# A change to a kernel

A Trainium2 kernel in raw Bass. Each change is traced through the code before it is run; then its result is given, and at the end why.

## The inputs

From the reference program:

~~~python
D_MODEL = 1024
BATCH = 1
SEQ = 256
DEPTH = 2
HEAD_DIM = 64
ROPE_DIM = HEAD_DIM // 4
ROPE_THETA = 500000.0
NORM_EPS = 1e-6
NEG_INF = -1e30
FORCE_SCORE = 1e6
NSA_HEADS = 8
NSA_KV_GROUPS = 2
NSA_HPG = NSA_HEADS // NSA_KV_GROUPS
CMP_LEN = 32
CMP_STRIDE = 16
SLC_BLOCK = 64
SLC_TOPK = 16
WINDOW = 512
FOX_HEADS = 8
Q_BLOCK = 128
SLC_SUB = 32
NSA_Q = NSA_HEADS * HEAD_DIM
NSA_KV = NSA_KV_GROUPS * HEAD_DIM
NSA_GATES = 3 * NSA_HEADS
FOX_W = FOX_HEADS * HEAD_DIM
A_SPLITS = (NSA_Q, NSA_KV, NSA_KV, NSA_KV, NSA_KV, NSA_KV, NSA_KV, NSA_GATES, FOX_W, FOX_W, FOX_W, FOX_HEADS)
IN_A_WIDTH = sum(A_SPLITS)
MIX_A_WIDTH = NSA_Q + FOX_W
GLA_HEADS = 4
GLA_DK = D_MODEL // 2
GLA_DV = D_MODEL
GLA_DK_HEAD = GLA_DK // GLA_HEADS
GLA_DV_HEAD = GLA_DV // GLA_HEADS
GLA_RANK = 16
GLA_TAU = 16.0
GLA_CHUNK = 64
C_SPLITS = (GLA_DK, GLA_DK, GLA_DV, GLA_DV, GLA_RANK)
IN_C_WIDTH = sum(C_SPLITS)
D_FF = ((8 * D_MODEL // 3 + 127) // 128) * 128
N_EXPERTS = 8
TOP_K = 2
~~~

The reference program's inputs, by name, type and shape:

~~~text
x: float32 [1, 256, 1024]
a_norm: float32 [1, 1024]
a_w_in: float32 [1, 1024, 2848]
a_q_norm: float32 [1, 64]
a_k_norm: float32 [1, 64]
a_pe_k: float32 [1, 32, 64]
a_pe_v: float32 [1, 32, 64]
a_cmp_k_w1: float32 [1, 2048, 64]
a_cmp_k_w2: float32 [1, 64, 64]
a_cmp_v_w1: float32 [1, 2048, 64]
a_cmp_v_w2: float32 [1, 64, 64]
a_gate_bias: float32 [1, 24]
a_fox_q_norm: float32 [1, 64]
a_fox_k_norm: float32 [1, 64]
a_fox_f_bias: float32 [1, 8]
a_w_out: float32 [1, 1024, 1024]
f_norm: float32 [1, 1024]
f_w_gate: float32 [1, 1024, 2816]
f_w_up: float32 [1, 1024, 2816]
f_w_down: float32 [1, 2816, 1024]
c_norm: float32 [1, 1024]
c_w_in: float32 [1, 1024, 3088]
c_w_a2: float32 [1, 16, 512]
c_b_a: float32 [1, 512]
c_o_norm: float32 [1, 256]
c_w_out: float32 [1, 1024, 1024]
m_norm: float32 [1, 1024]
m_router: float32 [1, 1024, 8]
m_w_gate: float32 [1, 8, 1024, 2816]
m_w_up: float32 [1, 8, 1024, 2816]
m_w_down: float32 [1, 8, 2816, 1024]
~~~

## The kernel

This version passes the check below. Parts that the changes do not touch are left out, as marked.

~~~python
from contextlib import ExitStack
import concourse.bass as bass
import numpy as np
from concourse import mybir
F32 = mybir.dt.float32
F32R = mybir.dt.float32r
BF16 = mybir.dt.bfloat16
I32 = mybir.dt.int32
U32 = mybir.dt.uint32
ALU = mybir.AluOpType
ACT = mybir.ActivationFunctionType
AX = mybir.AxisListType
P = 128
SEQ, DM = 256, 1024
NT = SEQ // P
NK = DM // P
HD = 64
NH = 8
NG = 2
# ... lines 20 to 22 left out
DFF = 2816
CH = 256
NCH = DFF // CH
BLK = 512
UB = 4
RAW = 6
SPLIT = 3
NE = 8
# ... lines 31 to 33 left out
GH = 4
GB = 8
GE = 32
NGE = P // GE
NED = NGE - 1 + GE // GB - 1
A_IN_CG, C_IN_CG = 6, 6
U_A_IN = 0
U_A_OUT = U_A_IN + A_IN_CG * NK // UB
U_FFN = U_A_OUT + 2 * NK // UB
CHUNK_UNITS = (NK + 4) // UB
U_C_IN = U_FFN + NCH * CHUNK_UNITS
U_C_OUT = U_C_IN + C_IN_CG * NK // UB
U_MOE = U_C_OUT + 2 * NK // UB
EXP_UNITS = NCH * CHUNK_UNITS
# ... lines 48 to 51 left out
FRONT_WIDTH = {1: 288}
C_ID, C_TRI, C_ONES, C_IOTA, C_BD = 0, 128, 256, 384, 512
# ... lines 54 to 61 left out
C_FOLD = C_REP + 2 * P
C_END = C_FOLD + NE
R_QN, R_KN, R_FQ, R_FK, R_ON, R_GB, R_FB = 0, 64, 128, 192, 256, 512, 536
R_NORM = 544
# ... lines 66 to 69 left out
R_END = R_PE + 2 * 16
# ... lines 71 to 110 left out
def trunk(nc, x_d, w_d, const_d, mask_d, small_d, comp_d, wa2_d, out_d):
    ctx = ExitStack()
    with ctx:
        def sb(name, shape, dt=F32):
            return ctx.enter_context(nc.sbuf_tensor(name, shape, dt))
        def sem(name):
            return ctx.enter_context(nc.semaphore(name))
# ... lines 118 to 121 left out
        hn = sb("hn", [P, NT, DM])
        hT_hi = sb("hT_hi", [P, NK, SEQ], F32R)
        hT_lo = sb("hT_lo", [P, NK, SEQ], F32R)
        sw = sb("sw", [P, 384], F32R)
        cst = sb("cst", [P, C_END])
        msk_bits = sb("msk_bits", [P, 1024 + P], mybir.dt.uint16)
        msk = msk_bits[:, :].bitcast(BF16)
        sml = sb("sml", [P, R_END])
        wa2 = sb("wa2", [32, 512])
        ss = sb("ss", [P, NT])
        rstd = sb("rstd", [P, NT])
        mhalf = sb("mhalf", [P, 32])
        esc = sb("esc", [P, 2, 512])
        oss = sb("oss", [P, NT * GH])
# ... lines 136 to 141 stand in the diff
            def __init__(self):
                self.at = 0
# ... lines 144 to 152 left out
        ident = cst[:, C_ID:C_ID + P]
# ... lines 154 to 159 left out
        bank = [ctx.enter_context(nc.psum_tensor(f"bank{i}", [P, 512], F32)) for i in range(8)]
# ... lines 161 to 205 left out
        kt = cg_(NED * NT * 512).rearrange("p (i t n) -> p i t n", i=NED, t=NT)
        qt = cg_(2 * NT * 512).rearrange("p (i t n) -> p i t n", i=2, t=NT)
        a1T = cg_(SEQ)
        roots, root_diag = esc[:, 0, 0:SEQ], esc[:, 1, 0:SEQ]
# ... lines 210 to 215 left out
        def before_edge(a_, i):
            block_, width = (P, (i + 1) * GE) if i < NGE - 1 else (GE, (i - NGE + 2) * GB)
# ... lines 218 to 250 left out
        cur = cf(4).rearrange("p (w t) -> p w t", w=2)
        over = cf(2 * NE).rearrange("p (w n) -> p w n", w=2)
# ... lines 253 to 260 stand in the diff
            gate_e fox_z fox_l fox_lf cum aug headT_psum headT foxT_psum foxT cmp_s cmp_d cmp_e cmp_p
            cmp_pT_psum cmp_pT cmp_o scores rowmax probs probsT_psum probsT pv o_done gu silu hact h2T_psum
            h2T a1 a1_sb z zb absz soft decay gla_qk gla_vr prod_zero kt_zero diag_arg diag_exp prod diag
            k_arg k_exp kt q_arg q_exp qt cross att far_arg far_exp far_ops far_psum far_sb gla_o gla_ss
            gla_rstd mixed first_rows logitsT_psum logitsT logits gap gap_exp picked rank route disp
# ... lines 266 to 271 stand in the diff
        for br in range(3):
            for t in range(NT):
# ... lines 274 to 287 left out
        def pos_d(c, drain):
            return EXP_UNITS - NCH + c if drain and c >= NCH - 2 else 3 * c + 6
# ... lines 290 to 297 left out
        def _(sp):
            def fetch(u):
# ... lines 300 to 310 stand in the diff
            for u in range(3, RAW):
                fetch(u)
            def stream(first, last, hole):
                with sp.Fori(first, last) as it:
                    for s_ in range(RAW):
                        sp.wait_ge(S["w_lo"], (it - 1) * RAW + s_ + 1)
                        sp.dma_start(raw[:, s_, :, :], w_d[bass.ds(it * RAW + (s_ + hole), 1), :, :]
                                     .rearrange("a p (b n) -> p (a b) n", b=UB)).then_inc(s_loaded[s_], 16)
            def single(u):
                sp.wait_ge(S["w_lo"], u - RAW + 1)
# ... lines 321 to 328 left out
            sp.wait_ge(S["route"], 1)
            n_over = sp.value_load(ovi[0:1, 0:1], min_val=0, max_val=OVER_ROUNDS)
            with sp.Fori(0, OVER_ROUNDS) as r:
                with sp.If(n_over > r):
                    who = sp.value_load(ovi[0:1, bass.ds(r + 1, 1)], min_val=0, max_val=NE - 1)
                    for i, at in enumerate(EXP_ORDER):
                        sp.wait_ge(S["w_lo"], r * EXP_UNITS + (U_END + max(0, i - RAW + 1)))
                        sl = (U_END + i) % RAW
                        sp.dma_start(raw[:, sl, :, :],
                                     w_d[bass.ds(who * EXP_UNITS + (U_MOE + at), 1), :, :]
                                     .rearrange("a p (b n) -> p (a b) n", b=UB)).then_inc(s_loaded[sl], 16)
            for t in range(NT):
                sp.wait_ge(S["x_ready"], n_over * 4 + (X_MOE + 4 * NE - 2 * (NT - 1 - t)))
                sp.dma_start(out_d[t * P:(t + 1) * P, :], x[:, t, :]).then_inc(S["out"], 16)
            sp.wait_ge(S["out"], NT * 16)
        @block.gpsimd
        def _(pool):
# ... lines 346 to 355 left out
            def norm(n):
                pool.wait_ge(S["ss"], NT * (n + 1))
                inv_root(rstd[:], ss[:], DM, NT, "rstd")
            norm(0)
            for i, n in enumerate((8, 16, 16, 16)):
                pool.wait_ge(S["head_ss"], i + 1)
                inv_root(hrs[:, i, 0:n], hss[:, i, 0:n], HD, n, "head_rstd")
# ... lines 363 to 372 stand in the diff
                pool.wait_ge(S["gla_ss"], GH * (t + 1))
                inv_root(ors[:, t * GH:(t + 1) * GH], oss[:, t * GH:(t + 1) * GH], 256, GH, "gla_rstd")
            norm(3)
        @block.tensor
        def _(pe):
            mm = nc.tensor.matmul
            def mm3(out_, a_hi, a_lo, b_hi, b_lo, start, stop):
# ... lines 380 to 402 stand in the diff
                return last
# ... lines 404 to 414 stand in the diff
                    for t in range(NT):
                        last = mm3(bank[banks[t]][:, 0:width], hT_hi[:, k, t * P:(t + 1) * P],
                                   hT_lo[:, k, t * P:(t + 1) * P], w_h[:, 0:width], w_l[:, 0:width],
# ... lines 418 to 430 stand in the diff
            for v in range(2):
                for g in range(NG):
                    for t in range(NT):
                        last = nc.tensor.transpose(bank[v][0:HD, (g * NT + t) * P:(g * NT + t + 1) * P],
# ... lines 435 to 440 stand in the diff
                for j in range(16):
                    last = mm(bank[2][0:HD, v * 32:v * 32 + 30], cw1[:, v, j, :],
# ... lines 443 to 525 left out
            def turn(u):
# ... lines 527 to 533 left out
            def pv(u):
# ... lines 535 to 537 left out
                if u == 0 or seq_of(u - 1) != sq_:
                    pe.wait_ge(S["o_done"], sq_ + 1)
# ... lines 540 to 553 left out
            for u in range(AU):
                if u + 2 < AU:
                    qk(u + 2)
                turn(u)
# ... lines 558 to 567 stand in the diff
                if t == 0:
# ... lines 569 to 577 stand in the diff
                    last.then_inc(S["units_used"], 1)
                elif half:
                    last.then_inc(S["gu"], 1)
            def hidden_T(i):
                pe.wait_ge(S["hact"], i + 1)
                if i:
                    pe.wait_ge(S["h2T"], i)
                for j in range(2):
                    last = nc.tensor.transpose(bank[2][:, j * P:(j + 1) * P], hact[:, i % 2, j * P:(j + 1) * P], ident)
                last.then_inc(S["h2T_psum"], 1)
            def down(i):
                c, t = steps[i]
                u = U_FFN + dense_d(c)
                if t == 0:
                    pe.wait_ge(S["w_lo"], u + 1)
# ... lines 593 to 598 left out
                if t == 1:
                    last.then_inc(S["units_used"], 1)
                elif c == NCH - 1:
                    last.then_inc(S["first_rows"], 1)
# ... lines 603 to 618 stand in the diff
                pe.wait_ge(S["root_diag"], 1)
                for t in range(NT):
                    last = mm(bank[7][:, t * P:(t + 1) * P], ones, root_diag[:, t * P:(t + 1) * P], start=True, stop=True)
                last.then_inc(S["roots_psum"], 1)
            def channels(cg, b0):
                for k in range(NK):
# ... lines 625 to 627 left out
                    if b % UB == 0:
                        pe.wait_ge(S["w_lo"], U_C_IN + b // UB + 1)
                    w_h, w_l = block_at(U_C_IN, b)
# ... lines 631 to 634 left out
                    if b % UB == UB - 1:
                        last.then_inc(S["units_used"], 1)
# ... lines 637 to 655 left out
            def cross(t):
                if t:
                    pe.wait_ge(S["att"], t)
                for h in range(GH):
                    hs = slice(h * P, (h + 1) * P)
                    for i in range(1, NGE):
                        at = h * P + i * GE
# ... lines 663 to 673 left out
            pe.wait_ge(S["kt"], 1)
# ... lines 675 to 685 left out
            for t in range(NT):
# ... lines 687 to 689 left out
                for h in range(GH):
# ... lines 691 to 693 left out
                    if t == 1:
                        last = mm(o, far[:, h * P:(h + 1) * P], gv[:, 0, h * 256:(h + 1) * 256],
# ... lines 696 to 706 stand in the diff
            for t in range(NT):
                last = mm(bank[4][:, SEQ + t * 8:SEQ + t * 8 + 8], hact[0:16, 0, t * P:(t + 1) * P],
                          cst[0:16, C_FOLD:C_FOLD + NE], start=True, stop=True)
# ... lines 710 to 821 left out
            expert(NE - 1, U_MOE + (NE - 1) * EXP_UNITS, 1, drain=True)
# ... lines 823 to 825 left out
                    expert(e, U_END, 0, fresh=True, drain=True, second=True)
# ... lines 827 to 862 stand in the diff
            for cg in range(A_IN_CG):
                split(2 * cg + 4)
                w = FRONT_WIDTH.get(cg, BLK)
                act.wait_ge(S["units_used"], 2 * (cg + 1))
# ... lines 867 to 871 left out
                if cg == 2:
                    act.wait_ge(S["hid_in"], 1)
                    A(gel[0:HD, 1, 0:60], gel[0:HD, 2, 0:60], ACT.Tanh, scale=0.7978845608028654).then_inc(S["tanh"], 1)
                    act.wait_ge(S["gate_z"], 1)
                    A(gat, gat, ACT.Exp, scale=-1.0).then_inc(S["gate_e"], 1)
                    act.wait_ge(S["fox_z"], 1)
                    A(fz[:, 2, :], fz[:, 1, :], ACT.Exp, scale=-1.0).then_inc(S["act_chain"], 1)
                    act.wait_ge(S["act_chain"], 1)
                    A(fz[:, 3, :], fz[:, 2, :], ACT.Ln, bias=1.0).then_inc(S["fox_l"], 1)
# ... lines 881 to 886 left out
            A(sc, sc, ACT.Exp, scale=HD ** -0.5).then_inc(S["cmp_e"], 1)
            for i in range(8):
                w, t, half = i // 4, i // 2 % 2, i % 2
                act.wait_ge(S["foxT_psum"], i + 1)
                dst = (fqT, fkT)[w]
                nc.scalar.copy(dst[0:66, half * 4:half * 4 + 4, t * P:(t + 1) * P],
                               bank[i % 4][0:66, :].rearrange("p (h n) -> p h n", h=4)).then_inc(S["foxT"], 1)
            for u in range(AU):
# ... lines 895 to 899 left out
                for j in range(n):
                    last = A(pbuf[:, u % 2, j * kw:(j + 1) * kw], bank[SCORE_BANKS[u % 3]][:, j * kw:(j + 1) * kw], ACT.Exp,
# ... lines 902 to 912 stand in the diff
            for i, (c, t) in enumerate(steps):
                freed = U_FFN + dense_g(c, 0) + 1
                if t:
                    split(freed + 2)
                    act.wait_ge(S["units_used"], freed + 1)
# ... lines 918 to 934 stand in the diff
            split(U_C_IN + 3)
            split(U_C_IN + 4)
            act.wait_ge(S["absz"], 1)
            A(ge, ge, ACT.Exp, scale=-1.0).then_inc(S["act_chain"], 1)
            act.wait_ge(S["act_chain"], 2)
            A(ge, ge, ACT.Ln, bias=1.0).then_inc(S["soft"], 1)
            split(U_C_IN + 5)
            split(U_C_IN + 6)
            def vr(cg):
                act.wait_ge(S["units_used"], U_C_IN + 2 * (cg + 1))
                half = cg % 2
                for t in range(NT):
                    dst = (gv if cg < 4 else gr)[:, t, half * BLK:(half + 1) * BLK]
# ... lines 948 to 950 left out
                    A(dst, b[:, :], ACT.Copy if cg < 4 else ACT.Silu, scale=rstd[:, t:t + 1]).then_inc(S["gla_vr"], 1)
# ... lines 952 to 963 left out
            for i in range(2):
                act.wait_ge(S["q_arg"], i + 1)
                qv = q_view(i)
                A(qv, qv, ACT.Exp).then_inc(S["q_exp"], 1)
            for i in range(NED):
                act.wait_ge(S["k_arg"], i + 1)
                kv = k_view(i)
                A(kv, kv, ACT.Exp).then_inc(S["k_exp"], 1)
# ... lines 972 to 975 left out
            A(kbar, kbar, ACT.Exp).then_inc(S["far_exp"], 1)
            A(qbar, gb[:, 1, :], ACT.Exp).then_inc(S["far_exp"], 1)
# ... lines 978 to 981 left out
            nc.scalar.copy(far, bank[0][:, :]).then_inc(S["far_sb"], 1)
            act.wait_ge(S["prod"], NT * GB)
            for i in range(NT * GH):
                act.wait_ge(S["gla_o"], i // 2 + 1)
                if i >= 2:
                    act.wait_ge(S["gla_ss"], i - 1)
# ... lines 988 to 998 stand in the diff
            split(U_MOE + 2)
            act.wait_ge(S["gap"], 1)
            A(ee, ee, ACT.Exp).then_inc(S["gap_exp"], 1)
            def gathered_rows(e):
                for half in range(2):
                    act.wait_ge(S["rows_psum"], (e + 1) * 2 + (half + 1))
                    nc.scalar.copy(hn[:, 0, half * BLK:(half + 1) * BLK], bank[6 + half][:, :]).then_inc(S["rows"], 1)
            def gathered(e, par, half):
                act.wait_ge(S["xg_tmp"], (e + 1) * 2 + (half + 1))
                nc.scalar.copy(hT_hi[:, half * 4:half * 4 + 4, par * P:(par + 1) * P],
                               esc[:, half, :].rearrange("p (k n) -> p k n", k=4)).then_inc(S["xg_hi"], 1)
            def final_sums(e, used):
                act.wait_ge(S["units_used"], used)
# ... lines 1012 to 1014 left out
            def expert(e, base, par, loads, fresh=False, drain=False, second=False):
                def split_unit(pos):
# ... lines 1017 to 1020 left out
                    act.wait_ge(S["units_used"],
# ... lines 1022 to 1070 left out
        def _(dve):
# ... lines 1072 to 1077 left out
            def bc(ap, axis, n):
                a = ap.unsqueeze(axis)
                shape = list(a.shape)
                shape[axis] = n
                return a.to_broadcast(shape)
            def split(u):
# ... lines 1084 to 1126 stand in the diff
                s3 = sq[:, 0:n * HD].rearrange("p (r d) -> p r d", d=HD).rearrange("p (t h) d -> p t h d", t=NT)
                link(V.tensor_tensor(s3, src, src, ALU.mult))
                V.tensor_reduce(hss[:, which, 0:n], sq[:, 0:n * HD].rearrange("p (r d) -> p r d", d=HD), AX.X, ALU.add)\
# ... lines 1130 to 1138 left out
            def rope(v, tab, nh, ra, rb):
                link(V.tensor_tensor(ra, v[:, :, :, 0:16], bc(tab[:, :, 0:16], 2, nh), ALU.mult))
                V.tensor_tensor(rb[:, :, :, 0:8], v[:, :, :, 8:16], bc(tab[:, :, 16:24], 2, nh), ALU.mult)
                link(V.tensor_tensor(rb[:, :, :, 8:16], v[:, :, :, 0:8], bc(tab[:, :, 24:32], 2, nh), ALU.mult))
# ... lines 1143 to 1151 stand in the diff
                V.tensor_tensor(parts[:, :, 1, :], src, parts[:, :, 0, :].bitcast(F32), ALU.subtract)\
                 .then_inc(S["sw_lo"], 1)
            for v in range(2):
                dve.wait_ge(S["kc_psum"], v + 1)
                src = bank[v][0:HD, :].rearrange("p (g n) -> p g n", g=NG)
                V.tensor_copy(kc2[0:HD, v, :, :], src).then_inc(S["kc"], 1)
                V.tensor_copy(kc2[HD:P, v, :, 0:SEQ - 1], src[:, :, 1:SEQ]).then_inc(S["kc"], 1)
            dve.wait_ge(S["kc"], 4)
            for v in range(2):
                for g in range(NG):
                    first = kc2[:, v, g, :].rearrange("p (m j w) -> p j m w", j=8, w=2)[:, :, :, 0]
                    pe_ = sml[:, R_PE + 16 * v:R_PE + 16 * (v + 1)]
# ... lines 1164 to 1169 stand in the diff
            split(6)
            link(head_scale(keys, 4, 0, R_KN, keys, 1))
# ... lines 1172 to 1174 left out
            V.tensor_tensor(gat.rearrange("p (t n) -> p t n", t=NT), proj[1][:, :, 256:280],
                            bc(sml[:, R_GB:R_GB + 24], 1, NT), ALU.add).then_inc(S["gate_z"], 1)
# ... lines 1177 to 1283 left out
            def take(q):
# ... lines 1285 to 1288 left out
                if br == 2:
                    V.tensor_tensor(heads(oacc[:, t, 512:1024]), o, bc(fac[:, q, :], 2, HD), ALU.mult)\
                     .then_inc(S["o_done"], 1)
# ... lines 1292 to 1294 left out
                V.tensor_tensor(oacc[:, t, 0:512], oacc[:, t, 0:512], tmpo, ALU.add).then_inc(S["o_done"], 1)
            rowmax(0)
            rowmax(1)
            for u in range(AU):
# ... lines 1299 to 1302 left out
                    dve.wait_ge(S["pv"], u - 1)
                V.tensor_copy(ptb[:, u % 2, :], bank[2 + u % 2][:, :]).then_inc(S["probsT"], 1)
# ... lines 1305 to 1312 stand in the diff
            def h2_lower(i):
                dve.wait_ge(S["h2_hi"], i + 1)
                V.tensor_tensor(h2_lo[:, i % 2, :], bank[2][:, 0:CH], h2_hi[:, i % 2, :].bitcast(F32), ALU.subtract)\
                 .then_inc(S["h2T"], 1)
            for i, (c, t) in enumerate(steps):
                freed = U_FFN + dense_g(c, 0) + 1
                if t:
                    split(freed + 2)
# ... lines 1321 to 1341 stand in the diff
            dve.wait_ge(S["a1"], 1)
            dve.wait_ge(S["roots"], 1)
            V.tensor_tensor(a1T[0:32, :], bank[6][0:32, 0:SEQ], roots[0:32, :], ALU.mult).then_inc(S["a1_sb"], 1)
# ... lines 1345 to 1355 left out
            dve.wait_ge(S["units_used"], U_C_IN + 2)
# ... lines 1357 to 1452 left out
            for i in range(NED):
                if i + 2 < NED:
                    k_arg(i + 2)
                if i < 2:
                    dve.wait_ge(S["q_exp"], i + 1)
                    width = (GE, GB)[i]
# ... lines 1459 to 1469 left out
            V.tensor_tensor(kbar.rearrange("p (h n) -> p h n", h=GH),
                            gb[:, 0, :].rearrange("p (h n) -> p h n", h=GH)[:, :, P - 1:P].to_broadcast([P, GH, P]),
                            gb[:, 0, :].rearrange("p (h n) -> p h n", h=GH), ALU.subtract).then_inc(S["far_arg"], 1)
# ... lines 1473 to 1481 left out
            for i in range(NT * GH):
                t, h = i // GH, i % GH
                dve.wait_ge(S["gla_rstd"], t + 1)
                dve.wait_ge(S["gla_o"], 3 + h // 2)
                b = bank[GLA_BANKS[i // 2]]
# ... lines 1487 to 1495 stand in the diff
                V.scalar_tensor_tensor(hn_lo[:, t, :], x[:, t, :], rstd[:, t:t + 1], hn_hi[:, t, :].bitcast(F32),
                                       ALU.mult, ALU.subtract).then_inc(S["hn_lo"], 1)
# ... lines 1498 to 1508 left out
            V.tensor_tensor(ee, mx[:, :, 1], mx[:, :, 0], ALU.subtract).then_inc(S["gap"], 1)
# ... lines 1510 to 1513 left out
            V.tensor_tensor(picked, oh[:, 0, :, :], oh[:, 1, :, :], ALU.add).then_inc(S["picked"], 1)
# ... lines 1515 to 1551 left out
            def gathered(e, half):
                dve.wait_ge(S["xg_psum"], (e + 1) * 2 + (half + 1))
                gc = R_NORM + NK * 3 + 4 * half
# ... lines 1555 to 1557 left out
            def gathered_lower(e, par, half):
                at = (slice(None), slice(half * 4, half * 4 + 4), slice(par * P, (par + 1) * P))
# ... lines 1560 to 1568 left out
            def scattered(e, quarters, banks=SCATTER_BANKS):
                for i in quarters:
                    t, half = i // 2, i % 2
                    dve.wait_ge(S["scat"], e * 4 + (i + 1))
                    xs = x[:, t, half * BLK:(half + 1) * BLK]
                    V.tensor_tensor(xs, xs, bank[banks[i]][:, :], ALU.add).then_inc(S["x_ready"], 1)
# ... lines 1575 to 1635 left out
def pack_blocks(w):
    rows, cols = w.shape
# ... lines 1638 to 1654 left out
def layout(inp):
# ... lines 1656 to 1670 left out
    for e in range(NE):
        blocks = pack_ffn(a(inp["m_w_gate"])[0, e], a(inp["m_w_up"])[0, e], a(inp["m_w_down"])[0, e])
        units = blocks.reshape(NCH, CHUNK_UNITS, UB, P, BLK).transpose(0, 1, 3, 2, 4).reshape(NCH, CHUNK_UNITS, P, -1)
        at = U_MOE + e * EXP_UNITS
# ... lines 1675 to 1677 left out
    for at, name in ((R_QN, "a_q_norm"), (R_KN, "a_k_norm"), (R_FQ, "a_fox_q_norm"), (R_FK, "a_fox_k_norm"),
                     (R_ON, "c_o_norm"), (R_GB, "a_gate_bias"), (R_FB, "a_fox_f_bias")):
# ... lines 1680 to 1690 left out
        comp[:, 1024 * v:1024 * (v + 1)] = a(inp[f"a_cmp_{c}_w1"])[0].reshape(16, P, HD).transpose(1, 0, 2).reshape(P, -1)
        comp[0:HD, 2048 + HD * v:2048 + HD * (v + 1)] = a(inp[f"a_cmp_{c}_w2"])[0]
# ... lines 1693 to 1702 stand in the diff
SCORE_BANKS = (0, 1, 6)
# ... lines 1704 to 1714 left out
~~~

## The check

Each version is built for the chip and then run in the instruction-level simulator with its race detector on. The run must end, and the outputs must be finite and agree with the reference within bounds. A version can fail by a data race, a semaphore race, a deadlock, NaN or inf, wrong values, a read of memory that it has not written, or a refusal by the build. The simulator fills memory that was never written with NaN and refuses most reads of bytes that still belong to an earlier tile. The race detector takes semaphore waits and drains, with what follows from them, as order. Queue order serves between TensorE's matmuls and transposes, except in the row-tile case below; on another engine it does not order a compute instruction's write after an earlier compute instruction's read, whatever the distance. It also counts as data races, when nothing orders them, two engines on one PSUM bank and 32-partition quadrant, reads included; two matmuls from different row tiles of one tiling mode into one bank and quadrant; and two Pool instructions in which different Q7 cores both read or both write the same 16 partitions, the cores being counted from each operand's start partition. A wait on an engine's compute instruction covers its earlier compute instructions. Most reads of SBUF or PSUM bytes last written under another tensor's name are refused, padding included.

## Change 1, to the kernel above

~~~diff
--- before.py
+++ after.py
@@ -136,6 +136,7 @@
         ors = sb("ors", [P, NT * GH])
         mxi = sb("mxi", [P, 2, 8], U32)
         ovi = sb("ovi", [1, 4], I32)
+        ctx.enter_context(nc.sbuf_tensor("line_pad", [P, 8], F32))
         arena_ctx = ExitStack()
         arena = arena_ctx.enter_context(nc.sbuf_tensor("arena", [P, ARENA], F32))
         class Carve:
@@ -253,8 +254,8 @@
         osel = cf(OVER_ROUNDS * NE).rearrange("p (r n) -> p r n", r=OVER_ROUNDS)
         ovt = cf(NT * OVER_ROUNDS * NE).rearrange("p (t r n) -> p t r n", t=NT, r=OVER_ROUNDS)
         ovf = cf(4)
-        NAMES = """x_in const_in late_in w_hi w_lo units_used x_ready ss rstd root_diag roots_psum roots
-            tmp hT_psum hT_hi hT sw_hi sw_lo
+        NAMES = """x_in x_in1 ident_in gain_in const_in tile0 late_in w_hi w_lo units_used x_ready ss rstd root_diag roots_psum roots
+            hT_psum hT_hi hT sw_hi sw_lo
             dve_chain act_chain pool_chain
             hn_lo hn_hi y_hi xg_tmp xg_hi h2_hi m_h2_hi proj kc_psum kc blk hid hid_in tanh gelu cmp2
             cmp2_sb kcmp_ss kcmp_rstd kcmp kcmpT_psum kcmpT vrep vbd head_ss head_rstd head_done gate_z
@@ -266,6 +267,10 @@
             combT_psum combT rows_psum rows xg_psum xg cur m_silu m_hact m_h2T_psum m_h2T ysb scat out""".split()
         S = {n: sem(n) for n in NAMES}
         s_loaded = [sem(f"loaded{i}") for i in range(RAW)]
+        def turned_before(g):
+            return sum(NT * NK if j in GAINED else NT * 2 for j in range(g))
+        def turned_at(g, t, k):
+            return turned_before(g) + (t * NK + k + 1 if g in GAINED else t * 2 + k // 4 + 1)
         def loads_before(slot_, u):
             return len(range(slot_, u, RAW))
         att_units = []
@@ -300,11 +305,14 @@
                 hole = sum(u >= at for at in HOLES)
                 sp.dma_start(raw[:, u % RAW, :, :], w_d[u + hole, :, :].rearrange("p (b n) -> p b n", b=UB))\
                   .then_inc(s_loaded[u % RAW], 16)
-            sp.dma_start(x[:, :, :], x_d.rearrange("(t p) n -> p t n", p=P)).then_inc(S["x_in"], 16)
-            for dst, src in ((cst[:, :], const_d[:, :]), (sml[:, :], small_d[:, :])):
-                sp.dma_start(dst, src).then_inc(S["const_in"], 16)
-            for u in range(3):
-                fetch(u)
+            sp.dma_start(x[:, 0, :], x_d[0:P, :]).then_inc(S["x_in"], 16)
+            sp.dma_start(cst[:, C_ID:C_ID + P], const_d[:, C_ID:C_ID + P]).then_inc(S["ident_in"], 16)
+            sp.dma_start(sml[:, :], small_d[:, :]).then_inc(S["gain_in"], 16)
+            fetch(0)
+            sp.dma_start(x[:, 1, :], x_d[P:2 * P, :]).then_inc(S["x_in1"], 16)
+            fetch(1)
+            sp.dma_start(cst[:, C_ID + P:C_END], const_d[:, C_ID + P:C_END]).then_inc(S["const_in"], 16)
+            fetch(2)
             for dst, src in ((arena[:, scr0:scr0 + 2176], comp_d[:, :]), (msk_bits[:, :], mask_d[:, :]),
                              (wa2[:, :], wa2_d[:, :])):
                 sp.dma_start(dst, src).then_inc(S["late_in"], 16)
@@ -363,10 +371,10 @@
                 if i == 1:
                     pool.wait_ge(S["kcmp_ss"], 1)
                     inv_root(hrs[0:30, 4, 0:1], hss[0:30, 4, 0:1], HD, 1, "kcmp_rstd")
+            pool.wait_ge(S["x_ready"], 4)
+            nc.gpsimd.memset(kt, 0.0).then_inc(S["kt_zero"], 1)
             norm(1)
             norm(2)
-            pool.wait_ge(S["x_ready"], 8)
-            nc.gpsimd.memset(kt, 0.0).then_inc(S["kt_zero"], 1)
             pool.wait_ge(S["decay"], 1)
             nc.gpsimd.memset(prod, 0.0).then_inc(S["prod_zero"], 1)
             for t in range(NT):
@@ -380,23 +388,23 @@
                 mm(out_, a_hi, b_hi, start=start, stop=False)
                 mm(out_, a_hi, b_lo, start=False, stop=False)
                 return mm(out_, a_lo, b_hi, start=False, stop=stop)
-            def transposes(src, ready):
-                for i in range(4):
-                    half, t = i // 2, i % 2
-                    ready(i)
+            def transposes(src, g, t, ready):
+                for half in range(2):
+                    ready(half)
                     for j in range(4):
                         k = half * 4 + j
-                        last = nc.tensor.transpose(bank[i][:, j * P:(j + 1) * P], src[:, t, k * P:(k + 1) * P], ident)
+                        last = nc.tensor.transpose(bank[TURN_BANKS[g][t][half]][:, j * P:(j + 1) * P],
+                                                   src[:, t, k * P:(k + 1) * P], ident)
                     last.then_inc(S["hT_psum"], 1)
-            def turned_k(g, k):
-                if k % 4 == 0:
-                    pe.wait_ge(S["hT"], 4 * g + 2 + k // 2)
+            def turned_k(g, t, k):
+                if g in GAINED or k % 4 == 0:
+                    pe.wait_ge(S["hT"], turned_at(g, t, k))
             def keep_busy(n, b):
                 for _ in range(n):
                     mm(bank[b][:, :], mident, msk[:, 0:512], start=True, stop=True)
             def small_products(g, parts, dst):
                 for k in range(NK):
-                    turned_k(g, k)
+                    turned_k(g, 1, k)
                     w = parts[:, k, :, :].rearrange("p w n -> p (w n)")
                     mm(dst, w, hT_hi[:, k, :], start=(k == 0), stop=False)
                     last = mm(dst, w, hT_lo[:, k, :], start=False, stop=(k == NK - 1))
@@ -404,11 +412,9 @@
             def block_at(u0, b):
                 u = u0 + b // UB
                 return whi[:, u % SPLIT, b % UB, :], wlo[:, u % SPLIT, b % UB, :]
-            def group(u0, cg, banks, width=BLK, turn=None):
+            def group(u0, cg, banks, width=BLK):
                 for k in range(NK):
                     b = cg * NK + k
-                    if turn is not None:
-                        turned_k(turn, k)
                     if b % UB == 0:
                         pe.wait_ge(S["w_lo"], u0 + b // UB + 1)
                     w_h, w_l = block_at(u0, b)
@@ -418,13 +424,34 @@
                                    k == 0, k == NK - 1)
                     if b % UB == UB - 1:
                         last.then_inc(S["units_used"], 1)
-            pe.wait_ge(S["const_in"], CONST_DMAS * 16)
-            transposes(x, lambda i: pe.wait_ge(S["x_in"], 16))
+            def by_tile(u0, cg, banks, turn=None, hook_at=None, hook=None):
+                for t in range(NT):
+                    for k in range(NK):
+                        b = cg * NK + k
+                        if (t, k) == hook_at:
+                            hook()
+                        if turn is not None:
+                            turned_k(turn, t, k)
+                        if t == 0 and b % UB == 0:
+                            pe.wait_ge(S["w_lo"], u0 + b // UB + 1)
+                        w_h, w_l = block_at(u0, b)
+                        last = mm3(bank[banks[t]][:, :], hT_hi[:, k, t * P:(t + 1) * P],
+                                   hT_lo[:, k, t * P:(t + 1) * P], w_h, w_l, k == 0, k == NK - 1)
+                        if t == NT - 1 and b % UB == UB - 1:
+                            last.then_inc(S["units_used"], 1)
+                    if t == 0:
+                        last.then_inc(S["tile0"], 1)
+            pe.wait_ge(S["ident_in"], 16)
+            transposes(x, 0, 0, lambda half: pe.wait_ge(S["x_in"], 16))
             def in_group(cg):
                 if cg >= 2:
                     pe.wait_ge(S["proj"], 2 * (cg - 1))
                 b = 4 + 2 * (cg % 2)
-                group(U_A_IN, cg, (b, b + 1), FRONT_WIDTH.get(cg, BLK), 0 if cg == 0 else None)
+                if cg == 0:
+                    by_tile(U_A_IN, 0, (b, b + 1), 0, (0, 4),
+                            lambda: transposes(x, 0, 1, lambda half: pe.wait_ge(S["x_in1"], 16)))
+                else:
+                    group(U_A_IN, cg, (b, b + 1), FRONT_WIDTH.get(cg, BLK))
             in_group(0)
             in_group(1)
             pe.wait_ge(S["proj"], 2)
@@ -435,6 +462,7 @@
                                                    proj[0][:, t, v * P + g * HD:v * P + (g + 1) * HD], ident)
                 last.then_inc(S["kc_psum"], 1)
             in_group(2)
+            pe.wait_ge(S["const_in"], 16)
             pe.wait_ge(S["late_in"], 48)
             pe.wait_ge(S["blk"], 4)
             for v in range(2):
@@ -558,10 +586,11 @@
                 if u >= 1:
                     pv(u - 1)
             pv(AU - 1)
-            transposes(hn, lambda i: pe.wait_ge(S["o_done"], 8))
-            group(U_A_OUT, 0, (4, 5), turn=1)
-            group(U_A_OUT, 1, (6, 7))
-            transposes(x, lambda i: pe.wait_ge(S["x_ready"], i + 1))
+            transposes(hn, 1, 0, lambda half: pe.wait_ge(S["o_done"], 7))
+            by_tile(U_A_OUT, 0, A_OUT_BANKS[0], 1, (0, 4),
+                    lambda: transposes(hn, 1, 1, lambda half: pe.wait_ge(S["o_done"], 8)))
+            by_tile(U_A_OUT, 1, A_OUT_BANKS[1], None, (1, 2),
+                    lambda: transposes(x, 2, 0, lambda half: pe.wait_ge(S["x_ready"], 1 + 2 * half)))
             def gate_up(i, half):
                 c, t = steps[i]
                 u = U_FFN + dense_g(c, half)
@@ -569,9 +598,9 @@
                     pe.wait_ge(S["w_lo"], u + 1)
                 if half == 0 and i >= 2:
                     pe.wait_ge(S["hact"], i - 1)
-                if i < 2:
-                    pe.wait_ge(S["hT"], 8 + 2 * half + t + 1)
                 for k in range(4 * half, 4 * half + 4):
+                    if i < 2:
+                        turned_k(2, t, k)
                     last = mm3(bank[i % 2][:, :], hT_hi[:, k, t * P:(t + 1) * P], hT_lo[:, k, t * P:(t + 1) * P],
                                *block_at(u, k % 4), k == 0, k == NK - 1)
                 if t == 1:
@@ -603,16 +632,19 @@
             n = len(steps)
             for i in range(n):
                 gate_up(i, 0)
+                if i == 0:
+                    transposes(x, 2, 1, lambda half: pe.wait_ge(S["x_ready"], 2 + 2 * half))
                 gate_up(i, 1)
                 if i >= 1:
                     hidden_T(i - 1)
                 if i >= 2:
                     down(i - 2)
+            hidden_T(n - 1)
             down(n - 2)
-            hidden_T(n - 1)
             down(n - 1)
-            transposes(x, lambda i: pe.wait_ge(S["x_ready"], 4 + 2 * (i % 2) + i // 2 + 1))
-            keep_busy(9, 5)
+            for t in range(NT):
+                transposes(x, 3, t, lambda half: pe.wait_ge(S["x_ready"], 4 + 2 * t + half + 1))
+            keep_busy(4, 5)
             pe.wait_ge(S["sw_lo"], 2)
             small_products(3, sw_a1, bank[6][0:32, 0:SEQ]).then_inc(S["a1"], 1)
             def spread_roots():
@@ -696,11 +728,13 @@
                                   start=False, stop=True)
                     if h % 2:
                         last.then_inc(S["gla_o"], 1)
-            transposes(hn, lambda i: pe.wait_ge(S["mixed"], GH * (i % 2 + 1)))
-            group(U_C_OUT, 0, (4, 5), turn=4)
-            group(U_C_OUT, 1, (6, 7))
-            transposes(x, lambda i: pe.wait_ge(S["x_ready"], 8 + i + 1))
-            keep_busy(9, 5)
+            transposes(hn, 4, 0, lambda half: pe.wait_ge(S["mixed"], 2 * (half + 1)))
+            by_tile(U_C_OUT, 0, C_OUT_BANKS[0], 4, (0, 4),
+                    lambda: transposes(hn, 4, 1, lambda half: pe.wait_ge(S["mixed"], GH + 2 * (half + 1))))
+            by_tile(U_C_OUT, 1, C_OUT_BANKS[1], None, (1, 2),
+                    lambda: transposes(x, 5, 0, lambda half: pe.wait_ge(S["x_ready"], 8 + 1 + 2 * half)))
+            transposes(x, 5, 1, lambda half: pe.wait_ge(S["x_ready"], 8 + 2 + 2 * half))
+            keep_busy(3, 5)
             small_products(5, sw_router, bank[4][0:16, 0:SEQ]).then_inc(S["logitsT_psum"], 1)
             keep_busy(3, 5)
             pe.wait_ge(S["logitsT"], 1)
@@ -827,36 +861,42 @@
         @block.scalar
         def _(act):
             A = nc.scalar.activation
-            def norm(n):
-                for t in range(NT):
-                    if n == 0:
-                        act.wait_ge(S["x_in"], 16)
-                    else:
-                        act.wait_ge(S["x_ready"], 4 * n - (2 if n == 2 and t == 0 else 0))
-                    A(hn[:, t, :], x[:, t, :], ACT.Square, accum_out=ss[:, t:t + 1]).then_inc(S["ss"], 1)
+            def norm(n, t):
+                if n == 0:
+                    act.wait_ge(S[("x_in", "x_in1")[t]], 16)
+                elif n == 2:
+                    act.wait_ge(S["x_ready"], 4 + 2 * (t + 1))
+                else:
+                    act.wait_ge(S["x_ready"], (0, 0, 0, 8)[n] + 3 + t)
+                A(hn[:, t, :], x[:, t, :], ACT.Square, accum_out=ss[:, t:t + 1]).then_inc(S["ss"], 1)
             def split(u):
                 act.wait_ge(s_loaded[u % RAW], 16 * (u // RAW + 1))
                 if u >= SPLIT:
                     act.wait_ge(S["units_used"], u - SPLIT + 1)
                 nc.scalar.copy(whi[:, u % SPLIT, :, :], raw[:, u % RAW, :, :]).then_inc(S["w_hi"], 1)
-            def turned(g, gained=True, between=None):
-                for i in range(4):
-                    half, t = i // 2, i % 2
-                    if i == 2 and between is not None:
-                        between()
-                    if gained:
-                        act.wait_ge(S["tmp"], TMP[g] + i + 1)
-                        src = esc[:, i % 2, :]
-                    else:
-                        act.wait_ge(S["hT_psum"], 4 * g + i + 1)
-                        src = bank[i][:, :]
-                    nc.scalar.copy(hT_hi[:, half * 4:half * 4 + 4, t * P:(t + 1) * P],
-                                   src.rearrange("p (k n) -> p k n", k=4)).then_inc(S["hT_hi"], 1)
-            norm(0)
-            turned(0, between=lambda: split(0))
-            for u in range(1, 4):
-                split(u)
-            act.wait_ge(S["const_in"], CONST_DMAS * 16)
+            def turned(g, t):
+                cols = slice(t * P, (t + 1) * P)
+                for half in range(2):
+                    src = bank[TURN_BANKS[g][t][half]]
+                    act.wait_ge(S["hT_psum"], 4 * g + 2 * t + half + 1)
+                    if g not in GAINED:
+                        nc.scalar.copy(hT_hi[:, half * 4:half * 4 + 4, cols],
+                                       src[:, :].rearrange("p (k n) -> p k n", k=4)).then_inc(S["hT_hi"], 1)
+                        continue
+                    for j in range(4):
+                        k = half * 4 + j
+                        gc = R_NORM + NK * GAINED[g] + k
+                        A(hT_hi[:, k, cols], src[:, j * P:(j + 1) * P], ACT.Copy, scale=sml[:, gc:gc + 1])\
+                          .then_inc(S["hT_hi"], 1)
+            act.wait_ge(S["gain_in"], 16)
+            turned(0, 0)
+            split(0)
+            split(1)
+            turned(0, 1)
+            norm(0, 0)
+            norm(0, 1)
+            split(2)
+            split(3)
             for parts, src in small_weights:
                 nc.scalar.copy(parts[:, :, 0, :], src).then_inc(S["sw_hi"], 1)
             act.wait_ge(S["rstd"], 1)
@@ -902,11 +942,15 @@
                              scale=HD ** -0.5, bias=negm[:, seq_of(u), h0 + j:h0 + j + 1],
                              accum_out=sums[:, seq_of(u), h0 + j:h0 + j + 1])
                 last.then_inc(S["probs"], 1)
-            turned(1, False)
-            for u in range(U_A_OUT + 3, U_FFN + 2):
-                split(u)
-            turned(2)
-            norm(1)
+            turned(1, 0)
+            turned(1, 1)
+            split(U_A_OUT + 3)
+            split(U_FFN)
+            turned(2, 0)
+            split(U_FFN + 1)
+            norm(1, 0)
+            turned(2, 1)
+            norm(1, 1)
             split(U_FFN + 2)
             act.wait_ge(S["rstd"], 2)
             n_steps = len(steps)
@@ -918,17 +962,21 @@
                 else:
                     act.wait_ge(S["gu"], c + 1)
                 A(sg[:, i % 2, :], bank[i % 2][:, 0:CH], ACT.Silu, scale=rstd[:, t:t + 1]).then_inc(S["silu"], 1)
-                if t:
+                if t and c < NCH - 1:
                     split(freed + 3)
                 if i >= 1:
                     act.wait_ge(S["h2T_psum"], i)
                     nc.scalar.copy(h2_hi[:, (i - 1) % 2, :], bank[2][:, 0:CH]).then_inc(S["h2_hi"], 1)
-                if t and c:
+                if t and 0 < c < NCH - 1:
                     split(freed + 4)
+            split(U_C_IN)
             act.wait_ge(S["h2T_psum"], n_steps)
             nc.scalar.copy(h2_hi[:, (n_steps - 1) % 2, :], bank[2][:, 0:CH]).then_inc(S["h2_hi"], 1)
-            turned(3)
-            norm(2)
+            split(U_C_IN + 1)
+            turned(3, 0)
+            turned(3, 1)
+            norm(2, 0)
+            norm(2, 1)
             split(U_C_IN + 2)
             act.wait_ge(S["roots_psum"], 1)
             nc.scalar.copy(roots, bank[7][:, 0:SEQ]).then_inc(S["roots"], 1)
@@ -988,11 +1036,15 @@
                 b = bank[GLA_BANKS[i // 2]]
                 A(esc[:, i % 2, 0:256], b[:, i % 2 * 256:(i % 2 + 1) * 256], ACT.Square,
                   accum_out=oss[:, i:i + 1]).then_inc(S["gla_ss"], 1)
-            turned(4, False)
-            for u in range(U_C_OUT + 3, U_MOE + 2):
-                split(u)
-            turned(5)
-            norm(3)
+            turned(4, 0)
+            turned(4, 1)
+            split(U_C_OUT + 3)
+            split(U_MOE)
+            turned(5, 0)
+            norm(3, 0)
+            split(U_MOE + 1)
+            turned(5, 1)
+            norm(3, 1)
             act.wait_ge(S["rstd"], 4)
             for t in range(NT):
                 A(hn_hi[:, t, :], x[:, t, :], ACT.Copy, scale=rstd[:, t:t + 1]).then_inc(S["hn_hi"], 1)
@@ -1084,43 +1136,30 @@
                 dve.wait_ge(S["w_hi"], u + 1)
                 V.tensor_tensor(wlo[:, u % SPLIT, :, :], raw[:, u % RAW, :, :], whi[:, u % SPLIT, :, :].bitcast(F32),
                                 ALU.subtract).then_inc(S["w_lo"], 1)
-            def turned(g, gain=None, between=None):
-                def lower(i):
-                    half, t = i // 2, i % 2
-                    at = (slice(None), slice(half * 4, half * 4 + 4), slice(t * P, (t + 1) * P))
-                    dve.wait_ge(S["hT_hi"], 4 * g + i + 1)
-                    src = bank[i][:, :] if gain is None else esc[:, i % 2, :]
-                    V.tensor_tensor(hT_lo[at], src.rearrange("p (k n) -> p k n", k=4), hT_hi[at].bitcast(F32),
-                                    ALU.subtract).then_inc(S["hT"], 1)
-                for i in range(4):
-                    half = i // 2
-                    if i == 2 and between is not None:
-                        lower(0)
-                        lower(1)
-                        between()
-                    dve.wait_ge(S["hT_psum"], 4 * g + i + 1)
-                    if gain is not None:
-                        if i >= 2 and between is None:
-                            lower(i - 2)
-                        gc = R_NORM + NK * gain + 4 * half
-                        if i >= 2:
-                            dve.wait_ge(S["hT"], 4 * g + i - 1)
-                        V.tensor_tensor(esc[:, i % 2, :].rearrange("p (k n) -> p k n", k=4),
-                                        bank[i][:, :].rearrange("p (k n) -> p k n", k=4),
-                                        bc(sml[:, gc:gc + 4], 2, P), ALU.mult).then_inc(S["tmp"], 1)
-                    else:
-                        lower(i)
-                if gain is not None:
-                    lower(2)
-                    lower(3)
-            def residual(u0):
-                for cg in range(2):
-                    for j in ((3, 4), (5,))[cg]:
-                        split(u0 + j)
+            def turned(g, t):
+                cols = slice(t * P, (t + 1) * P)
+                for half in range(2):
+                    src = bank[TURN_BANKS[g][t][half]]
+                    if g not in GAINED:
+                        at = (slice(None), slice(half * 4, half * 4 + 4), cols)
+                        dve.wait_ge(S["hT_hi"], turned_at(g, t, half * 4))
+                        V.tensor_tensor(hT_lo[at], src[:, :].rearrange("p (k n) -> p k n", k=4),
+                                        hT_hi[at].bitcast(F32), ALU.subtract).then_inc(S["hT"], 1)
+                        continue
+                    for j in range(4):
+                        k = half * 4 + j
+                        gc = R_NORM + NK * GAINED[g] + k
+                        dve.wait_ge(S["hT_hi"], turned_at(g, t, k))
+                        V.scalar_tensor_tensor(hT_lo[:, k, cols], src[:, j * P:(j + 1) * P], sml[:, gc:gc + 1],
+                                               hT_hi[:, k, cols].bitcast(F32), ALU.mult, ALU.subtract)\
+                         .then_inc(S["hT"], 1)
+            def residual(u0, cg, t, banks, tiles):
+                if t == 0:
+                    dve.wait_ge(S["tile0"], tiles)
+                else:
                     dve.wait_ge(S["units_used"], u0 + 2 * (cg + 1))
-                    for t in range(NT):
-                        xs = x[:, t, cg * BLK:(cg + 1) * BLK]
-                        V.tensor_tensor(xs, xs, bank[4 + 2 * cg + t][:, :], ALU.add).then_inc(S["x_ready"], 1)
+                xs = x[:, t, cg * BLK:(cg + 1) * BLK]
+                V.tensor_tensor(xs, xs, bank[banks[cg][t]][:, :], ALU.add).then_inc(S["x_ready"], 1)
             def head_squares(src, nh, which, order):
                 n = NT * nh
                 dve.wait_ge(S["head_done"], order - 1)
@@ -1143,9 +1182,12 @@
                 return V.tensor_tensor(v[:, :, :, 0:16], ra, rb, ALU.add)
             def four(buf, nh):
                 return buf[:, 0:NT * nh * 16].rearrange("p (t h d) -> p t h d", t=NT, h=nh)
-            dve.wait_ge(S["const_in"], CONST_DMAS * 16)
-            turned(0, 0, lambda: split(0))
-            for u in range(1, 6):
+            dve.wait_ge(S["gain_in"], 16)
+            turned(0, 0)
+            split(0)
+            split(1)
+            turned(0, 1)
+            for u in range(2, 6):
                 split(u)
             dve.wait_ge(S["sw_hi"], 2)
             for parts, src in small_weights:
@@ -1164,6 +1206,7 @@
                     V.tensor_tensor(blkT[:, v, 0:8, g, :], first[:, :, 0:NCMP], bc(pe_[:, 0:8], 2, NCMP), ALU.add)
                     V.tensor_tensor(blkT[:, v, 8:16, g, :], first[:, :, 1:NCMP + 1], bc(pe_[:, 8:16], 2, NCMP),
                                     ALU.add).then_inc(S["blk"], 1)
+            dve.wait_ge(S["const_in"], 16)
             tab = cst[:, C_ROPE:C_ROPE + 64].rearrange("p (t n) -> p t n", t=NT)
             keys = proj[0][:, :, 256:512].rearrange("p t (h d) -> p t h d", h=4)
             head_squares(keys, 4, 0, 1)
@@ -1305,8 +1348,16 @@
                 if u - 1 in ends_seq:
                     take(ends_seq.index(u - 1))
             take(2 * 3 - 1)
-            turned(1)
-            residual(U_A_OUT)
+            turned(1, 0)
+            turned(1, 1)
+            residual(U_A_OUT, 0, 0, A_OUT_BANKS, 2)
+            split(U_A_OUT + 3)
+            residual(U_A_OUT, 0, 1, A_OUT_BANKS, 2)
+            split(U_FFN)
+            residual(U_A_OUT, 1, 0, A_OUT_BANKS, 3)
+            turned(2, 0)
+            residual(U_A_OUT, 1, 1, A_OUT_BANKS, 3)
+            split(U_FFN + 1)
             turned(2, 1)
             split(U_FFN + 2)
             dve.wait_ge(S["rstd"], 2)
@@ -1321,21 +1372,23 @@
                 dve.wait_ge(S["silu"], i + 1)
                 V.scalar_tensor_tensor(hact[:, i % 2, :], bank[i % 2][:, CH:2 * CH], rstd[:, t:t + 1], sg[:, i % 2, :],
                                        ALU.mult, ALU.mult).then_inc(S["hact"], 1)
-                if t:
+                if t and c < NCH - 1:
                     split(freed + 3)
                 if i >= 1:
                     h2_lower(i - 1)
-                if t and c:
+                if t and 0 < c < NCH - 1:
                     split(freed + 4)
+            split(U_C_IN)
             h2_lower(len(steps) - 1)
             for t in range(NT):
                 dve.wait_ge(S["first_rows"] if t == 0 else S["units_used"], 1 if t == 0 else U_C_IN)
                 for half in range(2):
                     xs = x[:, t, half * BLK:(half + 1) * BLK]
                     V.tensor_tensor(xs, xs, bank[4 + 2 * t + half][:, :], ALU.add).then_inc(S["x_ready"], 1)
-            turned(3, 2)
+            turned(3, 0)
+            turned(3, 1)
+            split(U_C_IN + 1)
             dve.wait_ge(S["rstd"], 3)
-            dve.wait_ge(S["hT"], 16)
             V.tensor_scalar(root_diag[:, 0:P], ident, rstd[:, 0:1], None, ALU.mult)
             V.tensor_scalar(root_diag[:, P:SEQ], ident, rstd[:, 1:2], None, ALU.mult).then_inc(S["root_diag"], 1)
             split(U_C_IN + 2)
@@ -1487,9 +1540,17 @@
                 V.scalar_tensor_tensor(hn[:, t, h * 256:(h + 1) * 256], b[:, i % 2 * 256:(i % 2 + 1) * 256],
                                        ors[:, i:i + 1], gr[:, t, h * 256:(h + 1) * 256], ALU.mult, ALU.mult)\
                  .then_inc(S["mixed"], 1)
-            turned(4)
-            residual(U_C_OUT)
-            turned(5, 3)
+            turned(4, 0)
+            turned(4, 1)
+            residual(U_C_OUT, 0, 0, C_OUT_BANKS, 4)
+            split(U_C_OUT + 3)
+            residual(U_C_OUT, 0, 1, C_OUT_BANKS, 4)
+            split(U_MOE)
+            residual(U_C_OUT, 1, 0, C_OUT_BANKS, 5)
+            turned(5, 0)
+            residual(U_C_OUT, 1, 1, C_OUT_BANKS, 5)
+            split(U_MOE + 1)
+            turned(5, 1)
             dve.wait_ge(S["rstd"], 4)
             def tokens_lower(t):
                 dve.wait_ge(S["hn_hi"], t + 1)
@@ -1693,10 +1754,12 @@
     return {"x": a(inp["x"])[0], "weights": stream, "constants": constants(), "masks": masks(), "small": small,
             "compress": comp, "w_a2": np.tile(a(inp["c_w_a2"])[0], (2, 1))}
 ARENA = 15616
-TMP = {0: 0, 2: 4, 3: 8, 5: 12}
+GAINED = {0: 0, 2: 1, 3: 2, 5: 3}
+TURN_BANKS = {0: ((0, 1), (2, 3)), 1: ((0, 1), (2, 3)), 2: ((2, 3), (4, 5)), 3: ((0, 1), (2, 3)),
+              4: ((0, 1), (2, 3)), 5: ((0, 1), (2, 3))}
+A_OUT_BANKS, C_OUT_BANKS = ((4, 5), (6, 7)), ((5, 6), (7, 4))
 CROSS_SPLITS = {0: 11, 3: 12}
 DIAG_SPLITS = {1: 9, 4: 10, 9: 13, 13: 14}
-CONST_DMAS = 2
 FAR_AT = 5
 SCATTER_BANKS, DRAIN_BANKS = (6, 7, 6, 7), (6, 7, 0, 1)
 GLA_BANKS = (5, 6, 7, 4)
~~~

### Trace

1. The hunks, in order.
- `line_pad` [P, 8], never accessed.
- Semaphores: `x_in1 ident_in gain_in tile0` added, `tmp` dropped.
- `turned_before`, `turned_at`: counts for `hT_hi` and `hT`.
- SP: `x` loaded per tile; `cst` split into `ident_in` and `const_in`; `sml` on `gain_in`.
- Pool: the `kt` memset moves ahead of `norm(1)`, wait `x_ready` 8 becomes 4.
- PE: `transposes` per (g, t) into `TURN_BANKS`; `by_tile` with hooks and `tile0`; `const_in` 16 after `in_group(2)`; `turned_k` in `gate_up`; `hidden_T(n - 1)` before `down(n - 2)`; `keep_busy` counts.
- ACT: `norm(n, t)`; `turned` reads PSUM directly, with `scale=sml[...]` in four pieces when gained; the `const_in` wait goes; splits reordered.
- DVE: `turned` by `scalar_tensor_tensor` from PSUM; `residual` per (cg, t); `hT` 16 wait removed; `const_in` 16 moved later.
- Constants `GAINED`, `TURN_BANKS`, `A_OUT_BANKS`, `C_OUT_BANKS`.

2. Counts. `turned_before` for g = 0..5 is 0, 16, 20, 36, 52, 56. U_A_OUT = 12, U_FFN = 16, U_C_IN = 16 + 33 = 49, U_C_OUT = 61, U_MOE = 65. `tile0` rises once per `by_tile`: 1 (A in), 2, 3 (A out), 4, 5 (C out), which matches the `residual` arguments. `hT_psum` rises in order (g, t, half), so `4 * g + 2 * t + half + 1` is right. Each new DMA has its own semaphore, waited at 16.

3. Gained `turned`, g = 0, t = 0, half = 0; source `bank[0]`, [128, 512] fp32, one bank.
- PE writes four transposes into `bank[0]`, `hT_psum` = 1.
- ACT waits `hT_psum` 1, then issues four reads with no wait between them: `A(hT_hi[:, k, cols], src[:, j * P:(j + 1) * P], ACT.Copy, scale=...)`, each `.then_inc(S["hT_hi"], 1)`. Columns 0:128, 128:256, 256:384, 384:512 give `hT_hi` 1, 2, 3, 4.
- DVE, k = 0: `dve.wait_ge(S["hT_hi"], turned_at(g, t, k))` with `turned_at(0, 0, 0)` = 0 + 0 + 0 + 1 = 1, then `scalar_tensor_tensor` reads `src[:, 0:128]`.
- k = 1 waits 2, k = 2 waits 3, k = 3 waits 4.

Is DVE's read of `bank[0][:, 0:128]` ordered against ACT's reads j = 1, 2, 3 of the same bank? The wait of 1 covers ACT's j = 0 only. ACT's later reads wait on nothing from DVE: `turned` on ACT contains only the `hT_psum` wait. Both cover partitions 0-127, all four quadrants. The Trainium skill, "PSUM — Partial Sum Buffer", states that two engines on one bank and quadrant collide, ScalarE read with VectorE read included, even at disjoint columns. The check counts that pair as a data race. Only k = 3 (wait 4) is behind all four ACT reads. Unordered pairs: DVE k = 0 with ACT j = 1..3, k = 1 with j = 2..3, k = 2 with j = 3.

4. Does anything earlier order them? Before `turned(0, 0)` DVE has only `wait_ge(S["gain_in"], 16)` and ACT the same, a DMA semaphore. No edge runs from DVE to ACT there. The old form had DVE alone read the bank into `esc`, and ACT read `esc`, so the conflict is new. It repeats on `bank[1]` (waits 5, 6, 7 against ACT count 8) and for g = 2, 3, 5; for g = 5, t = 1, half = 1 on `bank[3]` the waits are 69..72 with ACT finished only at 72.

5. Ungained `turned`, g = 1: ACT copies the whole bank in one instruction; DVE waits `turned_at(1, 0, 0)` = 17 and `turned_at(1, 0, 4)` = 18, each that very copy. Ordered.

6. Operand legality. The DVE instruction has one PSUM tensor input, an SBUF pointer scalar and an SBUF `in1`, both from partition 0; one PSUM input is allowed. The passing code prints `ACT.Copy` with a pointer scale into `hn_hi`, and `scalar_tensor_tensor` mult/subtract into `hn_lo`; those declarations are left out, while `hT_hi` and `hT_lo` are F32R and were written by the same two engines before. For a scaled Copy into F32R the Trainium skill does not say more, so the printed lines show no refusal but do not fully exclude one. `line_pad` adds 32 bytes per partition.

7. Deadlock at the start? PE: `ident_in`, `x_in`, transposes, `turned_k(0, 0, 0..3)` waits `hT` 1..4, `w_lo` 1. ACT and DVE both run `turned(0, 0)`, `split(0)`, `split(1)` without needing PE further. The hook at (0, 4) fills banks 2, 3, giving `hT_psum` 3, 4 before `turned(0, 1)` needs them. `units_used` 1 comes at t = 1, k = 3, which needs `hT` 12; ACT reaches `split(3)`, the first such wait, after `turned(0, 1)`. No cycle.

8. A-out phase. ACT `split(15)` waits `units_used` 13, given at `by_tile` cg 0, t = 1, k = 3, after both `turned(1, t)`. `x_ready` order is (cg0,t0)=1, (cg0,t1)=2, (cg1,t0)=3, (cg1,t1)=4. Tile 0 waits 1 and 3, tile 1 waits 2 and 4: correct halves. The hook at (1, 2) of cg 1 needs `x_ready` 3; DVE first passes `split(16)`, needing `units_used` 14 from cg 0, already given. `split(17)` on ACT needs 15, given at k = 3 after the hook. Banks 2, 3 for g = 2 were last read by DVE at `hT` 19, 20, which PE waited on. Banks 4, 5 were read at `x_ready` 1, 2; PE waited 3 earlier. Closed.

9. `x_ready` 4 for the `kt` memset. `kt` lies in the carved arena, and which FFN buffers share its bytes is in lines left out; no finding is drawn.

10. FFN end. ACT `split(49)` waits `units_used` 47, `split(50)` waits 48. PE `hidden_T(n - 1)` needs `hact` n and `h2T` n - 1, both issued on DVE before `split(U_C_IN)`. The unit order `dense_g`, `dense_d` is left out, so the numbers cannot be run further.

11. Removed waits. `hT` 16 guarded `esc` against `turned(3)`; `esc` is no longer used there. ACT loses `const_in`; it reads `sml` behind `gain_in`. What `small_weights` reads is not printed. DVE reaches `C_ROPE` behind the new `const_in` wait.

12. C-out phase: bank 5 is rewritten after `mixed` 4 at the least, which covers DVE's reads i = 0, 1; `keep_busy(3, 5)` follows `x_ready` 12 and `small_products` on bank 4 likewise. `by_tile` t = 1 writes bank 6 after `mixed` 8.

13. Weighing. The bank conflict of step 3 is unordered on every schedule and falls in the first compute of the kernel, ahead of the open points in steps 9 to 11. Only a build refusal could precede it, and step 6 shows none. The run is expected to stop on a data race between ACT and DVE on `bank[0]`.

Verdict before the run: it fails with a data race (chance of passing: 4 in 100).

### Result

The version failed with a data race.

~~~text
PsumBankConflict: PSUM bank conflict (core 0): DVE READ(bank0) and the earlier Activation READ(bank0) both use PSUM bank 0, partitions 0-31, and nothing orders them: the earlier instruction is Activation instruction #4 and engine DVE is only synchronized with Activation instructions through #1.
Prior Instruction I-6355 : ACT Activation out=[dt.float32r@hT_hi_set+768:[[2048, 128], [1, 128]]] in=[dt.float32@bank0_set+384:[[512, 128], [1, 128]], 0, dt.float32@sml_set+547:[[804, 128], [1, 1]], 0] func=ActivationFunctionType.Copy  update:S[hT_hi]++1
Current Instruction I-8152 : DVE TensorScalarPtr wait:S[hT_hi]>=1 out=[dt.float32r@hT_lo_set:[[2048, 128], [1, 128]]] in=[dt.float32@bank0_set:[[512, 128], [1, 128]], dt.float32@sml_set+544:[[804, 128], [1, 1]], dt.float32@hT_hi_set:[[2048, 128], [1, 128]]] op0=AluOpType.mult reverse0=False op1=AluOpType.subtract reverse1=False apply_transpose=False is_tensor_scalar_addr=False is_scalar_tensor_tensor=True is_tensor_tensor_scan=False negate_second_output=False  update:S[hT]++1
~~~

## Trying a fix

Step 3 found it: ACT I-6355 is its k = 3 read of bank 0 (`sml` column 547, bank offset 384), Activation #4; DVE I-8152 waits `hT_hi` 1, which reaches #1 only. DVE has to wait for each bank's fourth ACT read, in every gained turn.

~~~diff
--- before.py
+++ after.py
@@ -1150,5 +1150,5 @@
                         k = half * 4 + j
                         gc = R_NORM + NK * GAINED[g] + k
-                        dve.wait_ge(S["hT_hi"], turned_at(g, t, k))
+                        dve.wait_ge(S["hT_hi"], turned_at(g, t, half * 4 + 3))
                         V.scalar_tensor_tensor(hT_lo[:, k, cols], src[:, j * P:(j + 1) * P], sml[:, gc:gc + 1],
                                                hT_hi[:, k, cols].bitcast(F32), ALU.mult, ALU.subtract)\
~~~

The four DVE reads of a bank now follow all four ACT reads, with counts 4, 8, 12, 16 for g = 0. ACT's gained `turned` issues the four reads of a bank with no wait between them, so the later count adds no cycle, and `hT` still rises once per k. Bank reuse and counts in both output phases agree. The main risk is hidden until now: the `kt` memset after `x_ready` 4 may share arena bytes with FFN buffers, whose carving is left out. Chance of passing: 77 in 100.

The patched version passed the check.

The run confirms that waiting for the fourth ACT read, `turned_at(g, t, half * 4 + 3)`, cures the fault in every gained turn; the patched version was not run on a chip. The three later waits of each half repeat a count already reached. DVE gives up starting on a bank while ACT still reads it, but `hT` still rises per k, so PE keeps its waits per k. The feared `kt` overlap, a guess at left-out lines, brought no failure.

## Why change 1 failed

The rule comes from the message and from the Trainium skill, "PSUM — Partial Sum Buffer": two engines must not use one bank and quadrant at once, reads and disjoint columns included. In the earlier kernel's gained path DVE alone read the bank, and ACT read `esc`.

On a chip, the same page reports that overlapping ScalarE and VectorE reads raise `PSUM_COLLISION` (status 1004) and mostly return wrong data; this kernel was not run there.

The trace in hindsight. Step 3 decided it. The message names a simulator conflict, so the build accepted the scaled Copy into F32R left open in step 6. Steps 9, 10 and 11 rested on left-out lines (`kt` overlap, `dense_g`, `dense_d`, `small_weights`), and step 12 partly did. The patched version keeps all of those lines and differs only in the DVE wait, so they hold under the check; that settles nothing about the chip.

To carry over. When one engine's access to a PSUM bank is split into several instructions and another engine accesses the same bank and quadrant, check that every such pair is ordered one way or the other. Where the first engine's later pieces do not wait for the second engine, its first access has to be ordered after the last piece, not only after the piece whose columns it needs.
